# A change to a kernel

A Trainium2 kernel in raw Bass. Each change is traced through the code before it is run; then its result is given, and at the end why.

## The inputs

From the reference program:

~~~python
D_MODEL = 1024
BATCH = 1
SEQ = 256
DEPTH = 2
HEAD_DIM = 64
D_MIX = D_MODEL
A_WIDTH = D_MIX // 4
A_GROUPS = A_WIDTH // HEAD_DIM
CHUNK = 128
B_WIDTH = D_MIX // 2
B_HEADS = B_WIDTH // HEAD_DIM
DILATED_PATTERNS = ((128, 1), (512, 4), (2048, 16))
C_WIDTH = D_MIX - A_WIDTH - B_WIDTH
C_HEADS = C_WIDTH // HEAD_DIM
RET_CHUNK = 128
ROPE_BASE = 10000.0
IN_COLS = 2 * A_WIDTH + 3 * B_WIDTH + 4 * C_WIDTH
N_GROUPS = 4
EXPERTS_PER_GROUP = 4
N_EXPERTS = N_GROUPS * EXPERTS_PER_GROUP
TOP_K_INNER = 2
EXPERT_HIDDEN = D_MODEL // 2
EPS = 1e-6
kernel_name = 'hybrid_gmlp_dilated_retention_hmoe'
_drawn_inputs = setup_inputs
def setup_inputs(seed: int = 0) -> dict:
    key = jax.random.key(seed)
    ks = jax.random.split(key, 20)
    L, D = DEPTH, D_MODEL
    def nrm(k, shape, scale):
        return scale * jax.random.normal(k, shape, jnp.float32)
    return {
        'x': nrm(ks[0], (BATCH, SEQ, D), 1.0),
        'norm1': 1.0 + nrm(ks[1], (L, D), 0.05),
        'w_in': nrm(ks[2], (L, D, IN_COLS), D ** -0.5),
        'a_ln_g': 1.0 + nrm(ks[3], (L, A_WIDTH), 0.05),
        'a_ln_b': nrm(ks[4], (L, A_WIDTH), 0.02),
        'a_ws': nrm(ks[5], (L, A_GROUPS, CHUNK, CHUNK), CHUNK ** -0.5),
        'a_bs': 1.0 + nrm(ks[6], (L, A_GROUPS, CHUNK), 0.1),
        'ret_gn': 1.0 + nrm(ks[7], (L, C_WIDTH), 0.05),
        'w_out': nrm(ks[8], (L, D_MIX, D), D_MIX ** -0.5),
        'norm2': 1.0 + nrm(ks[9], (L, D), 0.05),
        'router_g': nrm(ks[10], (L, D, N_GROUPS), D ** -0.5),
        'router_gb': nrm(ks[11], (L, N_GROUPS), 0.01),
        'router_e': nrm(ks[12], (L, D, N_EXPERTS), D ** -0.5),
        'router_eb': nrm(ks[13], (L, N_EXPERTS), 0.01),
        'w_gate': nrm(ks[14], (L, N_EXPERTS, D, EXPERT_HIDDEN), D ** -0.5),
        'w_up': nrm(ks[15], (L, N_EXPERTS, D, EXPERT_HIDDEN), D ** -0.5),
        'w_down': nrm(ks[16], (L, N_EXPERTS, EXPERT_HIDDEN, D), EXPERT_HIDDEN ** -0.5),
        'final_norm': 1.0 + nrm(ks[17], (D,), 0.05),
    }
def setup_inputs(seed=0):
    import zlib
    import numpy as np
    out = dict(_drawn_inputs(seed))
    spreads = {}
    factors = {'a_ln_b': 4.402, 'router_gb': 2.902}
    for name, (base, spread) in spreads.items():
        noise = np.random.default_rng([zlib.crc32(name.encode()), seed]).standard_normal(out[name].shape)
        drawn = base * np.exp(spread * noise) if base else spread * noise
        out[name] = jnp.asarray(drawn.astype(out[name].dtype))
    for name, factor in factors.items():
        out[name] = (out[name] * factor).astype(out[name].dtype)
    return out
~~~

## The kernel

This version passes the check below. Parts that the changes do not touch are left out, as marked.

~~~python
import numpy as np
import concourse.bass as bass
from concourse import mybir
from contextlib import ExitStack
F32 = mybir.dt.float32
F32R = mybir.dt.float32r
I32 = mybir.dt.int32
ALU = mybir.AluOpType
ACT = mybir.ActivationFunctionType
AX = mybir.AxisListType
P = 128
D = 1024
SEQ = 256
DEPTH = 2
T = SEQ // P
DC = D // P
HD = 64
COLS = 512
HID = D // 2
HC = HID // P
A_W, B_W, C_W = D // 4, D // 2, D // 4
GROUPS, PER_GROUP = 4, 4
# ... lines 23 to 28 stand in the diff
ROOT_MAGIC = float(0x5f3759df)
CONST_PARTS = [("ident", P), ("ones", P), ("logc", 3 * P), ("decay", 4 * 2 * P), ("cos", SEQ), ("sin", SEQ), ("swap", P),
# ... lines 31 to 35 left out
CONST_COLS = _n
# ... lines 37 to 66 left out
    put("slot", np.tile(1 + np.arange(SLOTS), (P, 1)))
# ... lines 68 to 70 left out
class Signal:
    def __init__(self, sem, turn, start=0):
# ... lines 73 to 78 stand in the diff
    with ctx:
        ctx.enter_context(nc.allow_non_contiguous_dma("small parameters"))
        def sb(name, shape, dt=F32):
            return ctx.enter_context(nc.sbuf_tensor(name, shape, dt))
        def signal(name, turn, start=0):
            return Signal(ctx.enter_context(nc.semaphore(name)), turn, start)
        def settle(eng):
            eng.sem_inc(settled.sem)
        def over(name, shape, offset):
            return nc.alloc_sbuf_tensor_at(name, shape, F32R, offset=offset)
        gate_b = sb("gate_b", [P, 2 * DC * HID])
        gate_a = sb("gate_a", [P, 2, DC, HID])
        gate_w = [gate_b.rearrange("p (e c n) -> p e c n", e=2, c=DC), gate_a]
        gate_a_at = nc.sbuf_base - 4 * 2 * DC * HID
        hT_parts = [over(f"hT_part{k}", [P, DC, SEQ], gate_a_at + 4 * k * DC * SEQ) for k in range(2)]
        piece_hi = [over("piece_hi0", [P, DC, COLS], gate_a_at + 4 * 2 * DC * SEQ)]
        up_w = sb("up_w", [P, 2, DC, HID])
        down_w = sb("down_w", [P, 2, HC, D])
        down_at = nc.sbuf_base - 4 * 2 * HC * D
        piece_lo = [over(f"piece_lo{s}", [P, DC, COLS], down_at + 4 * s * DC * COLS) for s in range(2)]
# ... lines 99 to 109 stand in the diff
            at += cols
            return gate_b[:, at - cols:at]
        qkb = shared(8 * SEQ).rearrange("p (c t) -> p c t", c=8)
        vb = shared(T * B_W).rearrange("p (t n) -> p t n", t=T)
# ... lines 114 to 127 stand in the diff
        bs = sb("bs", [P, 4])
        gain1 = sb("gain1", [P, DC])
        gain2 = sb("gain2", [P, DC])
# ... lines 131 to 134 left out
        rstd = sb("rstd", [P, 8])
# ... lines 136 to 151 left out
        more = sb("more", [P, 3])
# ... lines 153 to 166 stand in the diff
            return const[:, a:b]
        x_loaded, ident_loaded, const_loaded = [signal(n, 16) for n in ("x_loaded", "ident_loaded", "const_loaded")]
        gain1_loaded, ws_loaded = signal("gain1_loaded", 16), signal("ws_loaded", 16)
        mix_params_loaded, route_params_loaded = signal("mix_params_loaded", 16 * 4), signal("route_params_loaded", 16 * 5)
# ... lines 171 to 189 left out
        inner_ready, decayed = signal("inner_ready", 1), signal("decayed", 1)
        retained = signal("retained", 1)
        gelu_arg, gelu_exp, gelu_rec = [signal(n, 1) for n in ("gelu_arg", "gelu_exp", "gelu_rec")]
        gelu_done, ln_scaled, vn_ready = signal("gelu_done", 1), signal("ln_scaled", 1), signal("vn_ready", 1)
# ... lines 194 to 215 stand in the diff
        final_loaded = signal("final_loaded", 16)
# ... lines 217 to 222 left out
        PIECE_BANK = (0, 2, 0, 2, 0, 0)
# ... lines 224 to 233 left out
        @block.sync
# ... lines 235 to 242 stand in the diff
                        sp.wait_ge(downed.sem, downed.at(first, 0))
                    else:
                        sp.wait_ge(projected.sem, projected.at(l, j - 1))
                    settle(sp)
                    sp.dma_start(piece[s], src).then_inc(piece_loaded[s].sem, 16)
                def load_halves(dst, src, loaded, used, g, q, back=0, halves=(0, 1), experts=(0, 1)):
                    for b in halves:
                        if used is not None:
                            sp.wait_ge(used.sem, used.at(g, b + 1 - back * used.turn))
                            settle(sp)
                        if dst is up_w:
                            sp.dma_start(dst[:, :, 4 * b:4 * b + 4, :], src[bass.ds(q, 1), :, :, 4 * b:4 * b + 4, :]
# ... lines 255 to 261 stand in the diff
                            sp.dma_start(dst[:, e, part[0], part[1]], src[bass.ds(q, 1), :, e, part[0], part[1]]
                                         .rearrange("q p c n -> (q p) c n")).then_inc(loaded[b].sem, 16)
# ... lines 264 to 309 left out
        def _(pool):
            def load_mix_params(l):
                row = lambda a: a[bass.ds(l, 1), :]
                pool.dma_start(gain1[:], norm1[bass.ds(l, 1)].rearrange("l (p c) -> (l p) c", c=DC)).then_inc(gain1_loaded.sem, 16)
                pool.dma_start(ws[:], a_ws[bass.ds(l, 1)].rearrange("l g t s -> (l t) g s")).then_inc(ws_loaded.sem, 16)
                for dst, src in [
                        (bs[:], a_bs[bass.ds(l, 1)].rearrange("l g t -> (l t) g")),
                        (ln_g[:], row(a_ln_g).to_broadcast([P, A_W])),
                        (ln_b[:], row(a_ln_b).to_broadcast([P, A_W])),
# ... lines 319 to 325 stand in the diff
                    ins.then_inc(g_step.sem, 1)
                    pool.wait_ge(g_step.sem, g_step.at(l, step[0]))
# ... lines 328 to 359 left out
                pool.tensor_tensor(sgate[:], sgate[:], gn_g[:].unsqueeze(1).to_broadcast([P, T, C_W]), ALU.mult).then_inc(sgate_ready.sem, 1)
                for b in range(2):
                    part = slice(None), slice(4 * b, 4 * b + 4)
# ... lines 363 to 384 stand in the diff
            def square(t, dst):
                act.activation(dst[:], x[:, t, :], ACT.Square, accum_out=sumsq[:, t:t + 1]).then_inc(squared.sem, 1)
            act.wait_ge(x_loaded.sem, 16)
# ... lines 388 to 394 stand in the diff
                    act.activation(hT[:, 4 * b:4 * b + 4, t * P:(t + 1) * P], psum[:, 4 + bank, :].rearrange("p (c t) -> p c t", c=4),
                                   ACT.Copy).then_inc(turn_copied_a.sem, 1)
# ... lines 397 to 441 left out
                for k in range(4):
                    act.wait_ge(turned.sem, turned.at(l, 5 + k))
                    act.activation(hT_parts[0][part_of(k)], psum[:, 4 + k, :].rearrange("p (c t) -> p c t", c=4),
                                   ACT.Copy).then_inc(hT_hi_ready.sem, 1)
                split_hi(7)
                for t in range(T):
                    act.wait_ge(x_mixed.sem, x_mixed.at(l, t + 1))
# ... lines 449 to 477 stand in the diff
            act.wait_ge(last_rstd.sem, 1)
# ... lines 479 to 493 stand in the diff
                            ins = pe.transpose(psum[:, 4 + 2 * t + b, (c % 4) * P:(c % 4 + 1) * P], src[:, t, c::DC], ident)
# ... lines 495 to 641 left out
                pe.matmul(psum[:, 1, 0:32], C("before"), asg[:].rearrange("p t e -> p (t e)"), start=True, stop=False)
# ... lines 643 to 708 stand in the diff
            def inverse_roots(m, link):
# ... lines 710 to 712 left out
                for n in range(3):
# ... lines 714 to 716 left out
                    if n < 2:
# ... lines 718 to 727 stand in the diff
            dve.wait_ge(x_loaded.sem, 16)
# ... lines 729 to 735 stand in the diff
                    ins.then_inc(v_step.sem, 1)
                    dve.wait_ge(v_step.sem, v_step.at(l, step[0]))
                def split_lo(j, b):
                    part = slice(None), slice(4 * b, 4 * b + 4)
# ... lines 740 to 761 left out
                def store_attention(k, bank):
                    link(V.reciprocal(rdenom[:, k, :], denom[:, k, :]))
                    dve.wait_ge(attended.sem, attended.at(l, k + 1))
                    dst = h[:, :, A_W:A_W + B_W].rearrange("p t (j e d) -> p t j e d", e=2, d=HD)[:, :, :, k, :]
# ... lines 766 to 798 stand in the diff
                link(inverse_roots(T, link))
                V.tensor_tensor(spread.rearrange("p (t q) -> p t q", t=T), C("ident").unsqueeze(1).to_broadcast([P, T, P]),
                                rstd[:, 0:T].unsqueeze(2).to_broadcast([P, T, P]), ALU.mult).then_inc(spread_ready.sem, 1)
                dve.wait_ge(gain1_loaded.sem, gain1_loaded.at(l, 16))
# ... lines 803 to 805 left out
                for c in range(DC):
                    for t in range(T):
                        ins = V.scalar_tensor_tensor(hT[:, c, t * P:(t + 1) * P],
# ... lines 809 to 815 stand in the diff
                copy_piece(BQ, qkb[:, 2:4, :].rearrange("p c t -> p (c t)"))
                dve.wait_ge(ws_turned.sem, ws_turned.at(l, 1))
                V.tensor_tensor(wsT[:], psum[:, 7, :].rearrange("p (g t) -> p g t", g=4),
                                C("causal").unsqueeze(1).to_broadcast([P, 4, P]), ALU.mult).then_inc(ws_masked.sem, 1)
# ... lines 820 to 898 left out
                for n in range(2):
                    for t in range(T):
                        dve.wait_ge(out_done.sem, out_done.at(l, n * T + t + 1))
                        xs = x[:, t, n * COLS:(n + 1) * COLS]
# ... lines 903 to 908 left out
# ... lines 909 to 914 stand in the diff
# ... lines 915 to 941 left out
                link(V.scalar_tensor_tensor(R["rank"], psum[:, 1, 0:32].rearrange("p (t e) -> p t e", t=T), 1.0, R["assign"],
                                            ALU.add, ALU.mult))
                def combine_weights():
                    dve.wait_ge(route_exps.sem, route_exps.at(l, 1))
                    V.tensor_scalar(R["e1"], R["e"], 1.0, None, ALU.add)
                    link(V.tensor_reduce(R["gsum"], R["gexp"], AX.X, ALU.add))
                    V.reciprocal(R["gw"], R["gsum"])
                    link(V.reciprocal(R["w1"], R["e1"]))
# ... lines 950 to 957 stand in the diff
                    V.tensor_copy(items[:, 0:1], last_f[:])
                    for k in range(3):
                        ins = V.tensor_scalar(more[:, k:k + 1], fullest[:], SLOTS * (k + 1) + 0.5, float(PAIRS), ALU.is_gt, ALU.mult)
                    link(ins)
# ... lines 962 to 1001 stand in the diff
                step[0] += 1
                ins.then_inc(v_last.sem, 1)
                dve.wait_ge(v_last.sem, step[0])
            dve.wait_ge(squared.sem, squared.at(DEPTH, 1))
            dve.wait_ge(summed.sem, summed.at(DEPTH, 1))
            link(V.tensor_scalar(meansq[:, 0:T], sumsq[:], 1.0 / D, EPS, ALU.mult, ALU.add))
# ... lines 1008 to 1014 stand in the diff
def kernel(**inputs):
# ... lines 1016 to 1019 left out
    for name in NAMES:
        a = np.ascontiguousarray(inputs[name])
        arrays[f"in_{name}"] = a
        args.append(nc.dram_tensor(f"in_{name}", a.shape, mybir.dt.from_np(a.dtype), kind="ExternalInput").ap())
    arrays["table"] = constant_table()
    args.append(nc.dram_tensor("table", (P, CONST_COLS), F32, kind="ExternalInput").ap())
    args.append(nc.dram_tensor("out", (1, SEQ, D), F32, kind="ExternalOutput").ap())
    hybrid_trunk(nc, *args)
    return run(nc, [arrays], core_ids=[0]).results[0]["out"]
~~~

## The check

Each version is built for the chip and then run in the instruction-level simulator with its race detector on. The run must end, and the outputs must be finite and agree with the reference within bounds. A version can fail by a data race, a semaphore race, a deadlock, NaN or inf, wrong values, a read of memory that it has not written, or a refusal by the build. The simulator fills memory that was never written with NaN and refuses most reads of bytes that still belong to an earlier tile.

## Change 1, to the kernel above

~~~diff
--- before.py
+++ after.py
@@ -23,6 +23,8 @@
 EXPERTS = GROUPS * PER_GROUP
 PAIRS = EXPERTS // 2
 SLOTS = P // 2
+GROUP = 4
+GROUP_SLOTS = GROUP * P
 ROUTE = GROUPS + EXPERTS
 EPS = 1e-6
 NEG = -1e30
@@ -73,6 +75,10 @@
         self.sem, self.turn, self.start = sem, turn, start
     def at(self, i, k):
         return i * self.turn + (k + self.start)
+    def item(self, g0, i, k):
+        return g0 * self.turn + (i * self.turn + k + self.start)
+    def group(self, g0, q, k):
+        return (g0 >> 2) * self.turn + (q * self.turn + k + self.start)
 def hybrid_trunk(nc, x_in, norm1, w_in, a_ln_g, a_ln_b, a_ws, a_bs, ret_gn, w_out, norm2, router_g, router_gb,
                  router_e, router_eb, w_gate, w_up, w_down, final_norm, table, out):
     ctx = ExitStack()
@@ -99,11 +105,15 @@
         piece = [down_w[:, s].rearrange("p c n -> p (c n)").rearrange("p (c n) -> p c n", c=DC) for s in range(2)]
         x = sb("x", [P, T, D])
         h = sb("h", [P, T, D])
+        x_hi = over("x_hi", [P, T, DC, P], nc.sbuf_base - 4 * T * D)
         hT = sb("hT", [P, DC, SEQ])
-        xT = sb("xT", [P, 2, DC, P])
-        piece_hi.append(over("piece_hi1", [P, DC, COLS], nc.sbuf_base - 4 * DC * (SEQ + 2 * P)))
+        sb("xT_rest", [P, DC, GROUP_SLOTS - SEQ])
+        xT = nc.alloc_sbuf_tensor_at("xT", [P, DC, GROUP_SLOTS], F32, offset=nc.sbuf_base - 4 * DC * GROUP_SLOTS)
+        piece_hi.append(over("piece_hi1", [P, DC, COLS], nc.sbuf_base - 4 * DC * GROUP_SLOTS))
         const = sb("const", [P, CONST_COLS])
         za = sb("za", [P, T, 2 * A_W])
+        vgc = sb("vgc", [P, T, 2 * C_W])
+        x_lo = over("x_lo", [P, T, DC, P], nc.sbuf_base - 4 * T * D)
         at = 0
         def shared(cols):
             nonlocal at
@@ -114,14 +124,17 @@
         qkc = shared(4 * SEQ).rearrange("p (c t) -> p c t", c=4)
         rot = shared(4 * SEQ).rearrange("p (c t) -> p c t", c=4)
         probsT = shared(2 * 12 * P).rearrange("p (k b j t) -> p k b j t", k=2, b=3, j=4)
-        vgc = sb("vgc", [P, T, 2 * C_W])
         scores = sb("scores", [P, 4, 3 * P])
+        y_lo = over("y_lo", [P, D], nc.sbuf_base - 4 * D)
         work0 = sb("work0", [P, D])
         work1 = sb("work1", [P, D])
+        y_hi = over("y_hi", [P, D], nc.sbuf_base - 4 * D)
         work2 = sb("work2", [P, C_W * T])
+        pickT = over("pickT", [P, 2, T, P], nc.sbuf_base - 4 * C_W * T)
+        ws = sb("ws", [P, 4, P])
         sgate = sb("sgate", [P, T, C_W])
-        ws = sb("ws", [P, 4, P])
         wsT = sb("wsT", [P, 4, P])
+        pick = over("pick", [P, T, 2 * GROUP, SLOTS], nc.sbuf_base - 4 * T * GROUP_SLOTS)
         ln_g = sb("ln_g", [P, A_W])
         ln_b = sb("ln_b", [P, A_W])
         gn_g = sb("gn_g", [P, C_W])
@@ -153,14 +166,13 @@
         more_sum = sb("more_sum", [P, 1])
         last_f = sb("last_f", [P, 1])
         items = sb("items", [P, 2], I32)
-        pick = wsT.rearrange("p g t -> p (g t)").rearrange("p (o t e s) -> p o t e s", o=2, t=T, e=2)
-        pickw = sgate.rearrange("p t n -> p (t n)").rearrange("p (o t e s) -> p o t e s", o=2, t=T, e=2)
-        pickT = work2.rearrange("p (o t s) -> p o t s", o=2, t=T)
+        token_scales = sb("token_scales", [P, T, EXPERTS, 2])
+        rstd_sq = sb("rstd_sq", [P, T])
+        slot_scales = sb("slot_scales", [P, 2, 2])
         spread = work2[:, 0:SEQ]
         rstd_row = work2[:, SEQ:2 * SEQ]
         he, sig = work0[:, 0:HID], work0[:, HID:2 * HID]
         heT = scores.rearrange("p j s -> p (j s)")[:, 0:HID].rearrange("p (c s) -> p c s", c=HC)
-        y = work1
         psum = ctx.enter_context(nc.psum_tensor("psum", [P, 8, 512], F32))
         def C(name):
             a, b = CONST_AT[name]
@@ -194,22 +206,27 @@
         silu_exp, silu_rec, sgate_ready = [signal(n, 1) for n in ("silu_exp", "silu_rec", "sgate_ready")]
         spatial_done = signal("spatial_done", 1)
         out_done = signal("out_done", 2 * T)
-        rstd_ready, tokens_ready = signal("rstd_ready", 1), signal("tokens_ready", 1)
+        rstd_ready = signal("rstd_ready", 1)
+        x_hi_ready, x_lo_ready = signal("x_hi_ready", T), signal("x_lo_ready", T)
         routed, route_args, route_exps = signal("routed", 1), signal("route_args", 1), signal("route_exps", 1)
         assigned, ranked, items_ready = signal("assigned", 1), signal("ranked", 2), signal("items_ready", 1)
-        range_zeroed = signal("range_zeroed", 1)
+        range_zeroed, last_zeroed = signal("range_zeroed", 1), signal("last_zeroed", 1)
         settled = signal("settled", 0)
-        picked, gathered, xT_ready = signal("picked", 2), signal("gathered", 2), signal("xT_ready", 2)
-        pick_turned, pickT_ready, v_pick = signal("pick_turned", 1), signal("pickT_ready", 1), signal("v_pick", 3)
+        picked, ranks_cut = signal("picked", T), signal("ranks_cut", 1)
+        gathered, xT_ready = signal("gathered", DC), signal("xT_ready", DC)
+        pick_turned, pickT_ready = signal("pick_turned", 1, 1), signal("pickT_ready", 1)
+        scales_ready = signal("scales_ready", 1)
         gate_loaded = [[signal(f"gate_loaded{o}{b}", 32) for b in range(2)] for o in range(2)]
         up_loaded = [signal(f"up_loaded{b}", 16) for b in range(2)]
         down_loaded = [signal(f"down_loaded{b}", 32) for b in range(2)]
-        gated, upped, gate_exp = signal("gated", 2, 8), signal("upped", 2, 8), signal("gate_exp", 1)
+        gated, upped, gate_tanh = signal("gated", 2, 8), signal("upped", 2, 8), signal("gate_tanh", 1)
+        gate_open = signal("gate_open", 1)
         he_ready, he_turned, heT_ready = signal("he_ready", 1), signal("he_turned", 1), signal("heT_ready", 1)
-        downed, y_ready = signal("downed", 2, 8), signal("y_ready", 2)
+        downed, y_summed = signal("downed", 2, 8), signal("y_summed", 1)
+        y_hi_ready, y_lo_ready = signal("y_hi_ready", 2), signal("y_lo_ready", 2, 2)
         scattered, x_added = signal("scattered", 4), signal("x_added", 4, 2)
-        VSTEPS, VITEM, GSTEPS = 107, 3, 4
-        v_step, v_item = signal("v_step", VSTEPS), signal("v_item", VITEM)
+        VSTEPS, GSTEPS = 108, 4
+        v_step = signal("v_step", VSTEPS)
         v_last, g_step = signal("v_last", 0), signal("g_step", GSTEPS)
         gained, last_rstd = signal("gained", 1), signal("last_rstd", 1)
         out_ready, out_stored = [signal(f"out_ready{t}", 1) for t in range(T)], [signal(f"out_stored{t}", 16) for t in range(T)]
@@ -235,8 +252,8 @@
         def _(sp):
             sp.dma_start(x[:], x_in.rearrange("b (t p) d -> p (b t) d", p=P)).then_inc(x_loaded.sem, 16)
             sp.wait_ge(range_zeroed.sem, 1)
-            with sp.Fori(0, DEPTH) as l:
-                first = sp.value_load(items[0:1, 1:2], min_val=0, max_val=4 * PAIRS * DEPTH)
+            for l in range(DEPTH):
+                first = 0 if l == 0 else sp.value_load(items[0:1, 1:2], min_val=0, max_val=4 * PAIRS * DEPTH)
                 def load_piece(j, src):
                     s = j % 2
                     if j < 2:
@@ -255,7 +272,7 @@
                                          .rearrange("q p e c n -> (q p) e c n")).then_inc(loaded[b].sem, 16)
                             continue
                         if dst is down_w:
-                            part = slice(None), slice(b * COLS, (b + 1) * COLS)
+                            part = slice(2 * b, 2 * b + 2), slice(None)
                         else:
                             part = slice(4 * b, 4 * b + 4), slice(None)
                         for e in experts:
@@ -319,7 +336,7 @@
                         (gn_g[:], row(ret_gn).to_broadcast([P, C_W]))]:
                     pool.dma_start(dst, src).then_inc(mix_params_loaded.sem, 16)
             load_mix_params(0)
-            with pool.Fori(0, DEPTH) as l:
+            for l in range(DEPTH):
                 step = [0]
                 def link(ins):
                     step[0] += 1
@@ -363,22 +380,15 @@
                     pool.wait_ge(piece_hi_ready.sem, piece_hi_ready.at(l, 2 * SPLIT[6] + b + 1))
                     pool.tensor_tensor(piece_lo[0][part], piece[0][part], piece_hi[HI_BUFFER[6]][part].bitcast(F32),
                                        ALU.subtract).then_inc(piece6_split.sem, 1)
+                if l == DEPTH - 1:
+                    break
                 pool.wait_ge(turned.sem, turned.at(l, 8))
-                pool.wait_ge(rstd_ready.sem, rstd_ready.at(l, 1))
-                settle(pool)
-                for t in range(T):
-                    ins = pool.tensor_scalar(h[:, t, :], x[:, t, :], rstd[:, t:t + 1], None, ALU.mult)
-                ins.then_inc(tokens_ready.sem, 1)
-                load_mix_params(pool.snap((l + 1) & (DEPTH - 1)))
-                assert step[0] == GSTEPS, ("GSTEPS", step[0])
-            pool.wait_ge(mix_params_loaded.sem, 16 * 4 * (DEPTH + 1))
-            pool.wait_ge(gain1_loaded.sem, 16 * (DEPTH + 1))
-            pool.wait_ge(ws_loaded.sem, 16 * (DEPTH + 1))
-            pool.dma_start(za.rearrange("p t n -> p (t n)"),
-                           final_norm.rearrange("(a n) -> a n", a=1).to_broadcast([P, D])).then_inc(final_loaded.sem, 16)
+                load_mix_params(l + 1)
+            pool.wait_ge(decayed.sem, decayed.at(DEPTH - 1, 1))
+            pool.dma_start(C("decay"), final_norm.rearrange("(a n) -> a n", a=1).to_broadcast([P, D])).then_inc(final_loaded.sem, 16)
             pool.wait_ge(final_loaded.sem, 16)
             pool.wait_ge(summed.sem, DEPTH + 1)
-            pool.tensor_tensor(work1[:], x[:, 0, :], za.rearrange("p t n -> p (t n)"), ALU.mult).then_inc(gained.sem, 1)
+            pool.tensor_tensor(work1[:], x[:, 0, :], C("decay"), ALU.mult).then_inc(gained.sem, 1)
         @block.scalar
         def _(act):
             act.dma_start(const[:, 0:CONST_FIRST], table[:, 0:CONST_FIRST]).then_inc(ident_loaded.sem, 16)
@@ -388,7 +398,7 @@
             square(0, work0)
             act.wait_ge(piece_loaded[0].sem, 16)
             act.dma_start(const[:, CONST_FIRST:], table[:, CONST_FIRST:]).then_inc(const_loaded.sem, 16)
-            with act.Fori(0, DEPTH) as l:
+            for l in range(DEPTH):
                 def copy_turned(bank, count):
                     t, b = bank // 2, bank % 2
                     act.wait_ge(turned.sem, turned.at(l, count))
@@ -449,29 +459,43 @@
                     square(t, (work0, work1)[t])
                     copy_turned(2 * t, 9 + 2 * t)
                     copy_turned(2 * t + 1, 10 + 2 * t)
+                    act.activation(x_hi[:, t], x[:, t, :].rearrange("p (q c) -> p c q", c=DC), ACT.Copy).then_inc(x_hi_ready.sem, 1)
                 act.wait_ge(route_args.sem, route_args.at(l, 1))
                 act.activation(r["gexp"][:], r["gsh"][:], ACT.Exp)
                 act.activation(r["e"][:], r["d"][:], ACT.Exp).then_inc(route_exps.sem, 1)
-                def copy_pick(n, o):
-                    act.wait_ge(pick_turned.sem, pick_turned.at(n, 1))
-                    act.activation(pickT[:, o].rearrange("p t n -> p (t n)"), psum[:, 6, 0:SEQ], ACT.Copy).then_inc(pickT_ready.sem, 1)
-                act.wait_ge(items_ready.sem, items_ready.at(l, 1))
-                settle(act)
-                first = act.value_load(items[0:1, 0:1], min_val=0, max_val=4 * PAIRS * DEPTH)
+                first = 0 if l == 0 else act.value_load(items[0:1, 0:1], min_val=0, max_val=4 * PAIRS * DEPTH)
+                last = act.alloc_register(f"act_last{l}")
+                def copy_pick(g0, i):
+                    act.wait_ge(pick_turned.sem, pick_turned.item(g0, i, 1))
+                    act.activation(slot_scales[:, i % 2, :], psum[:, 5, 0:2], ACT.Copy)
+                    act.activation(pickT[:, i % 2].rearrange("p t n -> p (t n)"), psum[:, 4, 0:SEQ], ACT.Copy).then_inc(pickT_ready.sem, 1)
+                def copy_tokens(g0, q):
+                    for c in range(DC):
+                        act.wait_ge(gathered.sem, gathered.group(g0, q, c + 1))
+                        act.activation(xT[:, c, :], psum[:, 4 + c % 2, :], ACT.Copy, scale=gain2[:, c:c + 1]).then_inc(xT_ready.sem, 1)
+                def item(g0, i):
+                    act.wait_ge(pickT_ready.sem, pickT_ready.item(g0, i, 1))
+                    act.wait_ge(gated.sem, gated.item(g0, i, 2))
+                    act.activation(sig, psum[:, 0, :], ACT.Tanh, scale=slot_scales[:, i % 2, 0:1]).then_inc(gate_tanh.sem, 1)
+                    act.wait_ge(he_turned.sem, he_turned.item(g0, i, 1))
+                    act.activation(heT.rearrange("p c n -> p (c n)"), psum[:, 0, :], ACT.Copy).then_inc(heT_ready.sem, 1)
+                    if i == GROUP - 1:
+                        copy_tokens(g0, 1)
+                    if i < PAIRS - 1:
+                        copy_pick(g0, i + 1)
+                    for n, summed_up in ((0, y_summed.item(g0, i, 1)), (1, downed.item(g0, i, 2))):
+                        act.wait_ge((y_summed, downed)[n].sem, summed_up)
+                        act.activation(y_hi[:, n * COLS:(n + 1) * COLS], psum[:, 2 + n, :], ACT.Copy).then_inc(y_hi_ready.sem, 1)
+                act.reg_mov(last, 4 * PAIRS * DEPTH)
+                with act.Fori(first, last, PAIRS) as g0:
+                    copy_tokens(g0, 0)
+                    copy_pick(g0, 0)
+                    for i in range(PAIRS):
+                        item(g0, i)
+                        if i == 0:
+                            act.wait_ge(items_ready.sem, items_ready.at(l, 1))
+                            act.reg_load(last, items[0:1, 1:2])
                 last = act.value_load(items[0:1, 1:2], min_val=PAIRS, max_val=4 * PAIRS * DEPTH)
-                copy_pick(first + l, 0)
-                def item(g, o):
-                    act.wait_ge(gated.sem, gated.at(g, 2))
-                    act.activation(sig, psum[:, 0, :], ACT.Exp, scale=-1.0).then_inc(gate_exp.sem, 1)
-                    act.wait_ge(he_turned.sem, he_turned.at(g, 1))
-                    act.activation(heT.rearrange("p c n -> p (c n)"), psum[:, 0, :], ACT.Copy).then_inc(heT_ready.sem, 1)
-                    copy_pick(g + l + 1, 1 - o)
-                    for n in range(2):
-                        act.wait_ge(downed.sem, downed.at(g, n + 1))
-                        act.activation(y[:, n * COLS:(n + 1) * COLS], psum[:, 2 + n, :], ACT.Copy).then_inc(y_ready.sem, 1)
-                with act.Fori(first, last, 2) as g0:
-                    for o in range(2):
-                        item(act.snap(g0 + o), o)
                 act.wait_ge(x_added.sem, x_added.at(last, -1))
                 square(0, work0)
             act.wait_ge(gained.sem, 1)
@@ -479,15 +503,15 @@
             act.activation(h[:, 0, :], work1[:], ACT.Copy, scale=rstd[:, 0:1]).then_inc(out_ready[0].sem, 1)
         @block.tensor
         def _(pe):
-            for used in (gated, upped, downed):
+            for used in (gated, upped, downed, pick_turned):
                 for _ in range(used.start):
                     pe.nop().then_inc(used.sem, 1)
             ident = C("ident")
             pe.wait_ge(ident_loaded.sem, 16)
             pe.wait_ge(x_loaded.sem, 16)
             pe.wait_ge(range_zeroed.sem, 1)
-            with pe.Fori(0, DEPTH) as l:
-                prev = pe.value_load(items[0:1, 1:2], min_val=0, max_val=4 * PAIRS * DEPTH)
+            for l in range(DEPTH):
+                prev = 0 if l == 0 else pe.value_load(items[0:1, 1:2], min_val=0, max_val=4 * PAIRS * DEPTH)
                 def turn(src, t):
                     for b in range(2):
                         for c in range(4 * b, 4 * b + 4):
@@ -643,66 +667,95 @@
                 pe.matmul(psum[:, 1, 16:32], C("ones"), asg[:, 0, :], start=False, stop=True).then_inc(ranked.sem, 1)
                 pe.matmul(psum[:, 2, 0:EXPERTS], C("ones"), asg[:, 0, :], start=True, stop=False)
                 pe.matmul(psum[:, 2, 0:EXPERTS], C("ones"), asg[:, 1, :], start=False, stop=True).then_inc(ranked.sem, 1)
-                pe.wait_ge(tokens_ready.sem, tokens_ready.at(l, 1))
-                def gather(n, o, b):
-                    for c in range(4 * b, 4 * b + 4):
+                pe.wait_ge(x_hi_ready.sem, x_hi_ready.at(l, T))
+                last = pe.alloc_register(f"pe_last{l}")
+                def gather(g0, q):
+                    for c in range(DC):
+                        if c >= 2:
+                            pe.wait_ge(xT_ready.sem, xT_ready.group(g0, q, c - 1))
                         for t in range(T):
-                            ins = pe.matmul(psum[:, 4 + b, (c % 4) * P:(c % 4 + 1) * P], h[:, t, c::DC],
-                                            pick[:, o, t].rearrange("p e s -> p (e s)"), start=(t == 0), stop=(t == T - 1))
-                    ins.then_inc(gathered.sem, 1)
-                def turn_pick(n, o):
-                    pe.wait_ge(picked.sem, picked.at(n, 2))
+                            if c == 0:
+                                pe.wait_ge(picked.sem, picked.group(g0, q + l, t + 1))
+                                pe.wait_ge(x_lo_ready.sem, x_lo_ready.at(l, t + 1))
+                            for part in (x_hi, x_lo):
+                                ins = pe.matmul(psum[:, 4 + c % 2, :], part[:, t, c, :], pick[:, t].rearrange("p e s -> p (e s)"),
+                                                start=(t == 0 and part is x_hi), stop=(t == T - 1 and part is x_lo))
+                        ins.then_inc(gathered.sem, 1)
+                def turn_pick(g0, i):
+                    k = 2 * (i % GROUP)
                     for t in range(T):
-                        ins = pe.transpose(psum[:, 6, t * P:(t + 1) * P], pickw[:, o, t].rearrange("p e s -> p (e s)"), ident)
+                        pe.transpose(psum[:, 4, t * P:(t + 1) * P], pick[:, t, k:k + 2].rearrange("p e s -> p (e s)").bitcast(F32), ident)
+                    for e in range(2):
+                        for t in range(T):
+                            ins = pe.matmul(psum[e * SLOTS:(e + 1) * SLOTS, 5, 0:2], pick[:, t, k + e].bitcast(F32),
+                                            token_scales[:, t, 2 * i + e, :], start=(t == 0), stop=(t == T - 1))
                     ins.then_inc(pick_turned.sem, 1)
-                def item(g, u, o):
-                    for bank, w, loaded, turn_of, done in ((0, gate_w[o], gate_loaded[o], u, gated), (1, up_w, up_loaded, g, upped)):
+                def scatter(g0, i):
+                    for n in range(2):
+                        pe.wait_ge(y_hi_ready.sem, y_hi_ready.item(g0, i, n + 1))
+                        pe.wait_ge(y_lo_ready.sem, y_lo_ready.item(g0, i, n + 1))
+                        for t in range(T):
+                            pe.wait_ge(x_added.sem, x_added.item(g0, i, 2 * n + t - 1))
+                            for part in (y_hi, y_lo):
+                                ins = pe.matmul(psum[:, 6 + t, :], pickT[:, i % 2, t, :], part[:, n * COLS:(n + 1) * COLS],
+                                                start=(part is y_hi), stop=(part is y_lo))
+                            ins.then_inc(scattered.sem, 1)
+                def item(g0, i):
+                    o = i % 2
+                    halves = (g0 >> 1) + i // 2
+                    for bank, w, loaded, turn_of, done in ((0, gate_w[o], gate_loaded[o], halves, gated), (1, up_w, up_loaded, g0 + i, upped)):
                         for c in range(DC):
+                            if bank == 0 and i % GROUP == 0:
+                                pe.wait_ge(xT_ready.sem, xT_ready.group(g0, i // GROUP, c + 1))
                             if c % 4 == 0:
-                                if bank == 0:
-                                    pe.wait_ge(xT_ready.sem, xT_ready.at(g + l, c // 4 + 1))
                                 pe.wait_ge(loaded[c // 4].sem, loaded[c // 4].at(turn_of, loaded[0].turn))
                             for e in range(2):
-                                ins = pe.matmul(psum[e * SLOTS:(e + 1) * SLOTS, bank, :], xT[:, o, c, e * SLOTS:(e + 1) * SLOTS],
+                                k = (i % GROUP) * P + e * SLOTS
+                                ins = pe.matmul(psum[e * SLOTS:(e + 1) * SLOTS, bank, :], xT[:, c, k:k + SLOTS],
                                                 w[:, e, c, :], start=(c == 0), stop=(c == DC - 1))
                             if c % 4 == 3:
                                 ins.then_inc(done.sem, 1)
-                    n = g + l + 1
-                    pe.wait_ge(picked.sem, picked.at(n, 1))
-                    gather(n, 1 - o, 0)
-                    pe.wait_ge(he_ready.sem, he_ready.at(g, 1))
+                    if i > 0:
+                        scatter(g0, i - 1)
+                    pe.wait_ge(he_ready.sem, he_ready.item(g0, i, 1))
                     for c in range(HC):
                         ins = pe.transpose(psum[:, 0, c * P:(c + 1) * P], he[:, c::HC], ident)
                     ins.then_inc(he_turned.sem, 1)
-                    gather(n, 1 - o, 1)
-                    pe.wait_ge(x_added.sem, x_added.at(g, 0))
-                    turn_pick(n, 1 - o)
-                    pe.wait_ge(heT_ready.sem, heT_ready.at(g, 1))
-                    for n2 in range(2):
-                        pe.wait_ge(down_loaded[n2].sem, down_loaded[n2].at(g, 32))
-                        for c in range(HC):
-                            for e in range(2):
-                                ins = pe.matmul(psum[e * SLOTS:(e + 1) * SLOTS, 2 + n2, :], heT[:, c, e * SLOTS:(e + 1) * SLOTS],
-                                                down_w[:, e, c, n2 * COLS:(n2 + 1) * COLS], start=(c == 0), stop=(c == HC - 1))
-                        ins.then_inc(downed.sem, 1)
-                    pe.wait_ge(pickT_ready.sem, pickT_ready.at(n, 1))
-                    for n2 in range(2):
-                        pe.wait_ge(y_ready.sem, y_ready.at(g, n2 + 1))
-                        for t in range(T):
-                            pe.wait_ge(x_added.sem, x_added.at(g, 2 * n2 + t - 1))
-                            pe.matmul(psum[:, 6 + t, :], pickT[:, o, t, :], y[:, n2 * COLS:(n2 + 1) * COLS],
-                                      start=True, stop=True).then_inc(scattered.sem, 1)
-                pe.wait_ge(picked.sem, picked.at(prev + l, 1))
-                gather(None, 0, 0)
-                gather(None, 0, 1)
-                pe.wait_ge(items_ready.sem, items_ready.at(l, 1))
-                settle(pe)
-                last = pe.value_load(items[0:1, 1:2], min_val=PAIRS, max_val=4 * PAIRS * DEPTH)
-                turn_pick(prev + l, 0)
-                with pe.Fori(prev, last, 2) as g0:
-                    u = pe.snap(g0 >> 1)
-                    item(g0, u, 0)
-                    item(pe.snap(g0 + 1), u, 1)
+                    if i == GROUP - 1:
+                        pe.wait_ge(pickT_ready.sem, pickT_ready.item(g0, i, 1))
+                        gather(g0, 1)
+                    if i < PAIRS - 1:
+                        if (i + 1) % GROUP == 0:
+                            pe.wait_ge(xT_ready.sem, xT_ready.group(g0, 1, DC))
+                        else:
+                            pe.wait_ge(pickT_ready.sem, pickT_ready.item(g0, i, 1))
+                        turn_pick(g0, i + 1)
+                    pe.wait_ge(heT_ready.sem, heT_ready.item(g0, i, 1))
+                    for b in range(2):
+                        pe.wait_ge(down_loaded[b].sem, down_loaded[b].at(g0 + i, 32))
+                        for n in range(2):
+                            if b == 0:
+                                pe.wait_ge(y_lo_ready.sem, y_lo_ready.item(g0, i, n - 1))
+                            for c in range(2 * b, 2 * b + 2):
+                                for e in range(2):
+                                    ins = pe.matmul(psum[e * SLOTS:(e + 1) * SLOTS, 2 + n, :], heT[:, c, e * SLOTS:(e + 1) * SLOTS],
+                                                    down_w[:, e, c, n * COLS:(n + 1) * COLS], start=(c == 0), stop=(c == HC - 1))
+                            if n == 1:
+                                ins.then_inc(downed.sem, 1)
+                            elif b == 1:
+                                ins.then_inc(y_summed.sem, 1)
+                pe.reg_mov(last, 4 * PAIRS * DEPTH)
+                with pe.Fori(prev, last, PAIRS) as g0:
+                    gather(g0, 0)
+                    pe.wait_ge(scales_ready.sem, scales_ready.at(l, 1))
+                    pe.wait_ge(xT_ready.sem, xT_ready.group(g0, 0, DC))
+                    turn_pick(g0, 0)
+                    for i in range(PAIRS):
+                        item(g0, i)
+                        if i == 0:
+                            pe.wait_ge(items_ready.sem, items_ready.at(l, 1))
+                            pe.reg_load(last, items[0:1, 1:2])
+                    scatter(g0, PAIRS - 1)
         @block.vector
         def _(dve):
             V = nc.vector
@@ -718,10 +771,13 @@
                         link(ins)
                     y0 = rstd[:, 0:m]
                 return ins
-            V.memset(last_f[:], 0.0).then_inc(v_item.sem, 1)
+            V.memset(last_f[:], 0.0).then_inc(last_zeroed.sem, 1)
             V.memset(items[:], 0).then_inc(range_zeroed.sem, 1)
+            dve.wait_ge(last_zeroed.sem, 1)
             for k in range(x_added.start):
                 V.memset(more[:, k:k + 1], 0.0).then_inc(x_added.sem, 1)
+            for k in range(y_lo_ready.start):
+                V.memset(rstd_sq[:, k:k + 1], 0.0).then_inc(y_lo_ready.sem, 1)
             def square():
                 V.tensor_tensor_reduce(out=h[:, 1, :], in0=x[:, 1, :], in1=x[:, 1, :], scale=1.0, scalar=0.0,
                                        op0=ALU.mult, op1=ALU.add, accum_out=sumsq[:, 1:2]).then_inc(summed.sem, 1)
@@ -729,7 +785,7 @@
             square()
             dve.wait_ge(ident_loaded.sem, 16)
             dve.wait_ge(range_zeroed.sem, 1)
-            with dve.Fori(0, DEPTH) as l:
+            for l in range(DEPTH):
                 step = [0]
                 def link(ins):
                     step[0] += 1
@@ -766,33 +822,17 @@
                     V.tensor_tensor(dst, psum[:, bank, :].rearrange("p (t j d) -> p t j d", t=T, j=4),
                                     rdenom[:, k, :].rearrange("p (t j) -> p t j", t=T).unsqueeze(3).to_broadcast([P, T, 4, HD]),
                                     ALU.mult).then_inc(attn_stored.sem, 1)
-                def pick_next(n, col, o, between=None):
-                    def plink(k, ins):
-                        ins.then_inc(v_pick.sem, 1)
-                        dve.wait_ge(v_pick.sem, v_pick.at(n, k))
-                    cols = slice(0, 2) if isinstance(col, int) else bass.ds(col, 2)
+                def pick_group(g0, q):
+                    cols = slice(2 * GROUP * q, 2 * GROUP * (q + 1))
+                    dve.wait_ge(pick_turned.sem, pick_turned.item(g0, GROUP * q, 0))
                     for t in range(T):
-                        ins = V.tensor_tensor(pick[:, o, t], C("slot").unsqueeze(1).to_broadcast([P, 2, SLOTS]),
-                                              r["rank"][:, t, cols].unsqueeze(2).to_broadcast([P, 2, SLOTS]), ALU.is_equal)
-                        if t == 0:
-                            plink(1, ins)
-                    ins.then_inc(picked.sem, 1)
-                    dve.wait_ge(picked.sem, picked.at(n, 1))
-                    if between is not None:
-                        between()
-                    for t in range(T):
-                        ins = V.tensor_tensor(pickw[:, o, t], pick[:, o, t],
-                                              r["cw"][:, t, cols].unsqueeze(2).to_broadcast([P, 2, SLOTS]), ALU.mult)
-                        if t == 0:
-                            plink(2, ins)
-                    ins.then_inc(picked.sem, 1)
-                    rk = r["rank"][:, :, cols]
-                    plink(3, V.tensor_scalar(rk, rk, -float(SLOTS), None, ALU.add))
-                def copy_tokens(n, o):
-                    for b in range(2):
-                        dve.wait_ge(gathered.sem, gathered.at(n, b + 1))
-                        V.tensor_tensor(xT[:, o, 4 * b:4 * b + 4, :], psum[:, 4 + b, :].rearrange("p (c s) -> p c s", c=4),
-                                        gain2[:, 4 * b:4 * b + 4].unsqueeze(2).to_broadcast([P, 4, P]), ALU.mult).then_inc(xT_ready.sem, 1)
+                        V.tensor_tensor(pick[:, t], C("slot").unsqueeze(1).to_broadcast([P, 2 * GROUP, SLOTS]),
+                                        r["rank"][:, t, cols].unsqueeze(2).to_broadcast([P, 2 * GROUP, SLOTS]), ALU.is_equal).then_inc(picked.sem, 1)
+                def cut_ranks(g0, q):
+                    rk = r["rank"][:, :, 2 * GROUP * q:2 * GROUP * (q + 1)]
+                    dve.wait_ge(picked.sem, picked.group(g0, q + l, T))
+                    V.tensor_scalar(rk, rk, -float(SLOTS), None, ALU.add).then_inc(ranks_cut.sem, 1)
+                    dve.wait_ge(ranks_cut.sem, ranks_cut.group(g0, q + l, 1))
                 dve.wait_ge(squared.sem, squared.at(l, 1))
                 dve.wait_ge(summed.sem, summed.at(l, 1))
                 link(V.tensor_scalar(meansq[:, 0:T], sumsq[:], 1.0 / D, EPS, ALU.mult, ALU.add))
@@ -809,7 +849,7 @@
                                                      psum[:, 4 + 2 * t + c // 4, (c % 4) * P:(c % 4 + 1) * P], gain1[:, c:c + 1],
                                                      rstd_row[:, t * P:(t + 1) * P], ALU.mult, ALU.mult)
                     ins.then_inc(turn_copied_d.sem, 1)
-                prev = dve.value_load(items[0:1, 1:2], min_val=0, max_val=4 * PAIRS * DEPTH)
+                prev = 0 if l == 0 else dve.value_load(items[0:1, 1:2], min_val=0, max_val=4 * PAIRS * DEPTH)
                 dve.wait_ge(const_loaded.sem, 16)
                 dve.wait_ge(hT_hi_ready.sem, hT_hi_ready.at(l, 1))
                 V.tensor_tensor(hT_parts[1][:], hT[:], hT_parts[0][:].bitcast(F32), ALU.subtract).then_inc(hT_split.sem, 1)
@@ -909,6 +949,11 @@
                 link(V.tensor_scalar(meansq[:, 0:T], sumsq[:], 1.0 / D, EPS, ALU.mult, ALU.add))
                 inverse_roots(T, link).then_inc(rstd_ready.sem, 1)
                 dve.wait_ge(rstd_ready.sem, rstd_ready.at(l, 1))
+                def split_x(t):
+                    dve.wait_ge(x_hi_ready.sem, x_hi_ready.at(l, t + 1))
+                    V.tensor_tensor(x_lo[:, t], x[:, t, :].rearrange("p (q c) -> p c q", c=DC), x_hi[:, t].bitcast(F32),
+                                    ALU.subtract).then_inc(x_lo_ready.sem, 1)
+                split_x(0)
                 dve.wait_ge(routed.sem, routed.at(l, 1))
                 R = {k: t[:] for k, t in r.items()}
                 def both(op):
@@ -950,8 +995,12 @@
                     link(V.tensor_tensor(R["w1"], R["w1"], R["gw"], ALU.mult))
                     V.tensor_tensor(R["cw"], R["oh1"], r["w1"][:].to_broadcast([P, T, EXPERTS]), ALU.mult)
                     link(V.tensor_tensor(R["w2"], R["w1"], R["e"], ALU.mult))
+                    V.tensor_scalar(token_scales[:, :, :, 0], rstd[:, 0:T].unsqueeze(2).to_broadcast([P, T, EXPERTS]), 0.5, None, ALU.mult)
+                    link(V.scalar_tensor_tensor(rstd_sq[:], rstd[:, 0:T], 0.5, rstd[:, 0:T], ALU.mult, ALU.mult))
                     link(V.tensor_tensor(R["t1"], R["oh2"], r["w2"][:].to_broadcast([P, T, EXPERTS]), ALU.mult))
                     link(V.tensor_tensor(R["cw"], R["cw"], R["t1"], ALU.add))
+                    V.tensor_tensor(token_scales[:, :, :, 1], R["cw"], rstd_sq[:].unsqueeze(2).to_broadcast([P, T, EXPERTS]),
+                                    ALU.mult).then_inc(scales_ready.sem, 1)
                 def count_items():
                     dve.wait_ge(ranked.sem, ranked.at(l, 2))
                     link(V.tensor_reduce(fullest[:], psum[:, 2, 0:EXPERTS], AX.X, ALU.max))
@@ -962,40 +1011,44 @@
                     link(V.tensor_reduce(more_sum[:], more[:], AX.X, ALU.add))
                     link(V.scalar_tensor_tensor(last_f[:], last_f[:], float(PAIRS), more_sum[:], ALU.add, ALU.add))
                     V.tensor_copy(items[:, 1:2], last_f[:]).then_inc(items_ready.sem, 1)
-                def after_pick():
-                    count_items()
-                    combine_weights()
-                pick_next(prev + l, 0, 0, after_pick)
+                def add_items(g0, i):
+                    for n in range(2):
+                        for t in range(T):
+                            k = 2 * n + t
+                            dve.wait_ge(scattered.sem, scattered.item(g0, i, k + 1))
+                            xs = x[:, t, n * COLS:(n + 1) * COLS]
+                            V.tensor_tensor(xs, psum[:, 6 + t, :], xs, ALU.add).then_inc(x_added.sem, 1)
+                def item(g0, i):
+                    dve.wait_ge(gate_tanh.sem, gate_tanh.item(g0, i, 1))
+                    V.scalar_tensor_tensor(sig, sig, 1.0, psum[:, 0, :], ALU.add, ALU.mult).then_inc(gate_open.sem, 1)
+                    dve.wait_ge(gate_open.sem, gate_open.item(g0, i, 1))
+                    dve.wait_ge(upped.sem, upped.item(g0, i, 2))
+                    V.scalar_tensor_tensor(he, sig, slot_scales[:, i % 2, 1:2], psum[:, 1, :], ALU.mult, ALU.mult).then_inc(he_ready.sem, 1)
+                    if i > 0:
+                        add_items(g0, i - 1)
+                    if i == GROUP - 2:
+                        pick_group(g0, 1)
+                        cut_ranks(g0, 1)
+                    for n in range(2):
+                        dve.wait_ge(y_hi_ready.sem, y_hi_ready.item(g0, i, n + 1))
+                        ys = slice(n * COLS, (n + 1) * COLS)
+                        V.tensor_tensor(y_lo[:, ys], psum[:, 2 + n, :], y_hi[:, ys].bitcast(F32), ALU.subtract).then_inc(y_lo_ready.sem, 1)
+                pick_group(prev, 0)
+                split_x(1)
+                count_items()
+                cut_ranks(prev, 0)
+                combine_weights()
                 assert step[0] == VSTEPS, ("VSTEPS", step[0])
-                copy_tokens(prev + l, 0)
                 dve.wait_ge(items_ready.sem, items_ready.at(l, 1))
                 settle(dve)
                 last = dve.value_load(items[0:1, 1:2], min_val=PAIRS, max_val=4 * PAIRS * DEPTH)
-                def item(g, o):
-                    istep = [0]
-                    def ilink(ins):
-                        istep[0] += 1
-                        ins.then_inc(v_item.sem, 1)
-                        dve.wait_ge(v_item.sem, v_item.at(g, istep[0] + 1))
-                    pick_next(g + l + 1, dve.snap(((g + 1) & (PAIRS - 1)) * 2), 1 - o)
-                    dve.wait_ge(gate_exp.sem, gate_exp.at(g, 1))
-                    ilink(V.tensor_scalar(sig, sig, 1.0, None, ALU.add))
-                    ilink(V.reciprocal(sig, sig))
-                    ilink(V.tensor_tensor(sig, sig, psum[:, 0, :], ALU.mult))
-                    dve.wait_ge(upped.sem, upped.at(g, 2))
-                    V.tensor_tensor(he, sig, psum[:, 1, :], ALU.mult).then_inc(he_ready.sem, 1)
-                    copy_tokens(g + l + 1, 1 - o)
-                    for n in range(2):
-                        for t in range(T):
-                            k = 2 * n + t
-                            dve.wait_ge(scattered.sem, scattered.at(g, k + 1))
-                            xs = x[:, t, n * COLS:(n + 1) * COLS]
-                            V.tensor_tensor(xs, psum[:, 6 + t, :], xs, ALU.add).then_inc(x_added.sem, 1)
-                    dve.wait_ge(x_added.sem, x_added.at(g, 4))
-                    assert istep[0] == VITEM, ("VITEM", istep[0])
-                with dve.Fori(prev, last, 2) as g0:
-                    for o in range(2):
-                        item(dve.snap(g0 + o), o)
+                with dve.Fori(prev, last, PAIRS) as g0:
+                    for i in range(PAIRS):
+                        item(g0, i)
+                    pick_group(g0 + PAIRS, 0)
+                    cut_ranks(g0 + PAIRS, 0)
+                    add_items(g0, PAIRS - 1)
+                dve.wait_ge(x_added.sem, x_added.at(last, -1))
                 square()
             step = [0]
             def link(ins):
@@ -1008,7 +1061,7 @@
             inverse_roots(T, link).then_inc(last_rstd.sem, 1)
             dve.wait_ge(last_rstd.sem, 1)
             dve.wait_ge(final_loaded.sem, 16)
-            V.scalar_tensor_tensor(h[:, 1, :], x[:, 1, :], rstd[:, 1:2], za.rearrange("p t n -> p (t n)"),
+            V.scalar_tensor_tensor(h[:, 1, :], x[:, 1, :], rstd[:, 1:2], C("decay"),
                                    ALU.mult, ALU.mult).then_inc(out_ready[1].sem, 1)
 NAMES = ["x", "norm1", "w_in", "a_ln_g", "a_ln_b", "a_ws", "a_bs", "ret_gn", "w_out", "norm2", "router_g", "router_gb",
          "router_e", "router_eb", "w_gate", "w_up", "w_down", "final_norm"]
~~~

### Trace

1. Hunks in order.
- Constants GROUP=4 and GROUP_SLOTS=512; `Signal.item` and `Signal.group`.
- Overlays: `x_hi` on h, `xT` on hT plus `xT_rest`, `x_lo` on za and vgc, `y_lo` in scores, `y_hi` on work1, `pickT` on work2, `pick` on sgate and wsT. New small tiles `token_scales`, `rstd_sq`, `slot_scales`.
- Semaphores: `pick_turned` starts at 1, `y_lo_ready` at 2; `tokens_ready` and `v_item` are removed; VSTEPS becomes 108.
- SP: unrolled layers; down_w halves split by hidden chunk.
- Pool: token scaling removed; final_norm goes into `C("decay")`.
- ScalarE: x_hi copies, grouped token copies, Tanh, y_hi, a loop with a register bound, and `first` read at a new place.
- TensorE: grouped gather into banks 4 and 5, turned picks, delayed scatter into banks 6 and 7.
- VectorE: split_x, grouped picks, scales, y_lo, delayed adds; final norm from decay.

2. Overlay sizes, in words per partition. h is 2*1024 = x_hi 2*8*128. za is 1024 and vgc 1024, so x_lo's 2048 fits. hT 8*256 plus rest 8*256 gives xT 8*512. scores is 1536; y_lo takes words 512 to 1535 while heT takes 0 to 511. work1 is 1024 = y_hi. work2 is 512 = pickT 2*2*128. sgate 512 plus wsT 512 gives pick 2*8*64. The reorder of `ws` and `sgate` is what makes the last sum contiguous. All fit.

3. Does a group gather overwrite xT in use? `copy_tokens(g0, 1)` runs in ScalarE's item 3 and waits on `gathered`. TensorE issues `gather(g0, 1)` after item 3's gate and up matmuls, and the Trainium skill's TensorE page states that matmuls start and complete in program order. Closed.

4. Banks 4 and 5. At c=2 the gather waits `xT_ready.group(g0, q, 1)`, so bank 4's c=0 copy is done. Before `gather(g0, 1)` TensorE waits `pickT_ready.item(g0, 3, 1)` = g0+4, reached by `copy_pick(g0, 3)`, whose slot_scales copy of bank 5 precedes it on ScalarE. `turn_pick(g0, 4)` waits `xT_ready.group(g0, 1, DC)`. The next trip's gather follows `scatter(g0, 7)`, which waits a y_hi issued after `copy_pick(g0, 7)`. Closed.

5. pick reuse. In trip g0, item 2 of VectorE waits `pick_turned.item(g0, 4, 0)` = g0+5. One nop plus g0 earlier items plus items 0 to 3 give g0+5, and TensorE makes turn 3 within its item 2. No cycle. The prefetch `pick_group(g0 + PAIRS, 0)` waits g0+9, meaning all eight items are turned. Picked indices run (prev>>2)+l, then +1, then +2; the next layer begins with l+1, which skips exactly the unused prefetch. Closed.

6. y path. For item i, TensorE waits `y_lo_ready.item(g0, i, n - 1)`. With g0=0, i=1, n=0 that is 2-1+2 = 3: two memsets and item 0's first half. So bank 2 is free. y_hi is rewritten after y_summed of item i, and `scatter(g0, i - 1)` precedes that on TensorE. ScalarE reads bank 2 before VectorE does, through y_hi_ready. Closed.

7. Scatter. For k=2n+t the wait is 4(g0+i)+k+1, meaning the add two before it is done, the same bank 6+t. For i=0, k=0 it is 1, met by the memsets on `more`. Closed.

8. Arithmetic. Column 0 is 0.5*rstd and column 1 is cw*0.5*rstd². (tanh(rg/2)+1)*g*u*cw*0.5*r² equals cw*silu(rg)*(ru). Correct. The he operand takes one PSUM tensor plus a pointer scalar, which is legal.

9. Range registers. Who writes `items` before each read? VectorE's `count_items` in layer l does `V.tensor_copy(items[:, 0:1], last_f[:])` with the old last_f, and later `V.tensor_copy(items[:, 1:2], last_f[:]).then_inc(items_ready.sem, 1)`. So column 1 holds the end of the range and column 0 its start, both filled within layer l.
SP, TensorE and VectorE take layer 1's start from column 1: `pe.value_load(items[0:1, 1:2], ...)`. That is layer 0's end, written once and already awaited by each in layer 0 or through later dependencies. Good.

10. ScalarE differs: `first = 0 if l == 0 else act.value_load(items[0:1, 0:1], ...)`. The old code had `act.wait_ge(items_ready.sem, items_ready.at(l, 1))` and a settle before this read; both lines are removed and the wait now sits inside the loop, after `item(g0, 0)`. Does an earlier wait cover it? The nearest are `route_args.at(l, 1)` and the x_mixed and turned waits. VectorE signals route_args before the exps; its `count_items` comes after `pick_group(prev, 0)`, `split_x(1)` and `ranked.at(l, 2)`. No semaphore that ScalarE has waited on is incremented after layer 1's write of column 0. The reverse order is also absent: count_items waits on `ranked`, and split_x on `x_hi_ready`, both of which can be met before the load. The `route_exps` wait is later, in combine_weights. The read and the write of items[0, 0] are therefore unordered.

11. Values. In layer 0, last_f was memset to 0, so column 0 received 0. In layer 1 the correct start is layer 0's end, at least 8. An early read returns 0. ScalarE then enters its loop at g0=0 while the others begin at prev. `gathered.group(0, 0, 1)` = 1 was met in layer 0, so `copy_tokens` reads bank 4 and writes xT at once, unordered with layer 1's gather writes to that bank. That is a second unordered access following from the first. Layer 0 is clean because `first` is the constant 0.

12. Remaining places. decay is overwritten after `decayed.at(DEPTH - 1, 1)`. The bound `last` is a raw register reloaded in item 0 on ScalarE and TensorE; how Fori reads it is not printed, so nothing rests on it. down_w halves match: b=0 covers chunks 0 and 1, and `downed` rises once after each b. Closed.

13. Weighing. Buffers and counts hold; the fault is the ScalarE load of column 0 in layer 1 without the items_ready wait. It races with VectorE's write on every schedule. A stale 0 would also bring wrong data or surplus counts later, but the unordered access is met first. The forecast is a data race.

Verdict before the run: it fails with a data race (chance of passing: 6 in 100).

### Result

The version failed with a data race.

~~~text
RaceCondition: Single-core race (core 0)
READ(x) without proper synchronization with prior op WRITE(x) which is DVE instruction #259, but this READ is only synchronized with DVE instructions through #258.
Prior Instruction I-5352 : DVE TensorTensor wait:S[scattered]>=R[DVE_tmp_5349] out=[dt.float32@x_set+1536:[[2048, 128], [1, 512]]] in=[dt.float32@psum_set+3584:[[4096, 128], [1, 512]], dt.float32@x_set+1536:[[2048, 128], [1, 512]]] op=AluOpType.add  update:S[x_added]++1
Current Instruction I-5360 : DVE TENSOR_TENSOR_REDUCE wait:S[x_added]>=R[DVE_tmp_5357] out=[dt.float32@h_set+1024:[[2048, 128], [1, 1024]], dt.float32@sumsq_set+1:[[2, 128], [1, 1]]] in=[dt.float32@x_set+1024:[[2048, 128], [1, 1024]], dt.float32@x_set+1024:[[2048, 128], [1, 1024]], 0, 1] isa_opcode=174 verify=True op_name=TENSOR_TENSOR_REDUCE rd1_en=True subdim=0 shape=CustomDveShape.TTSS imm2=0.0 row=1 perf_max=0 stateful=False 
~~~

## Trying a fix

The message names VectorE's closing `square()`: it reads `x[:, 1, :]` while synchronized only through DVE #258; the add into x at offset 1536 is #259. That add is `add_items` with n=1, t=1. `x_added` has turn 4 and start 2, so all adds through `last` give 4*last+2; the change's new wait, `x_added.at(last, -1)`, gives 4*last+1. ScalarE's identical count suffices because it squares only t=0. VectorE must wait for `at(last, 0)`. Steps 10 and 11 also name a real slip, which this message does not show: ScalarE loads column 0 with neither order nor the right value assured. Column 1, read at the layer's top, already holds layer 0's awaited end, and VectorE rewrites it only after later ScalarE signals, such as `x_hi_ready`.

~~~diff
--- before.py
+++ after.py
@@ -400,4 +400,5 @@
             act.dma_start(const[:, CONST_FIRST:], table[:, CONST_FIRST:]).then_inc(const_loaded.sem, 16)
             for l in range(DEPTH):
+                first = 0 if l == 0 else act.value_load(items[0:1, 1:2], min_val=0, max_val=4 * PAIRS * DEPTH)
                 def copy_turned(bank, count):
                     t, b = bank // 2, bank % 2
@@ -464,5 +465,4 @@
                 act.activation(r["gexp"][:], r["gsh"][:], ACT.Exp)
                 act.activation(r["e"][:], r["d"][:], ACT.Exp).then_inc(route_exps.sem, 1)
-                first = 0 if l == 0 else act.value_load(items[0:1, 0:1], min_val=0, max_val=4 * PAIRS * DEPTH)
                 last = act.alloc_register(f"act_last{l}")
                 def copy_pick(g0, i):
@@ -1049,5 +1049,5 @@
                     cut_ranks(g0 + PAIRS, 0)
                     add_items(g0, PAIRS - 1)
-                dve.wait_ge(x_added.sem, x_added.at(last, -1))
+                dve.wait_ge(x_added.sem, x_added.at(last, 0))
                 square()
             step = [0]
~~~

The count 4*last+2 is reached exactly by the last add, so `square()` follows every write of x and cannot deadlock. ScalarE's moved load matches TensorE's load at the top of the layer and follows the `items_ready` wait of layer 0. No semaphore total changes. The remaining risk is a later fault in layer 1 or the final norm that the first race hid, or the register living across more code; both weigh less than the two mended faults. Chance of passing: 80 in 100.

The patched version passed the check.

The pass confirms that the two mends together satisfy the check; it was not run on a chip. The `at(last, 0)` wait cures the race that the first run reported. It adds one needed count and gives up no part of the change. Moving ScalarE's load cures the slip of step 10 by the printed lines, but no run tested that hunk alone. No further printed place needs this mend.

## Why change 1 failed

The Trainium skill's VectorE page decides it: the DRAIN does not make a same-engine read-after-write safe, so queue order on VectorE does not cover the last add. Before the change each item ended with `dve.wait_ge(x_added.sem, x_added.at(g, 4))`, which waited for every add. Harm on a chip is unclear: the square reads 512 columns of the row before it reaches the unwaited half.

The trace in hindsight. The trace forecast a data race but for another cause: steps 10 and 13 decided it on ScalarE's load of `items[0:1, 0:1]`, and the wait before `square()` was never tested.

Step 11 is false: "Layer 0 is clean because `first` is the constant 0". That constant does not touch layer 0's closing wait, which is one short.

Step 13 is false twice. "Buffers and counts hold": that count does not. "the fault is the ScalarE load of column 0 in layer 1 without the items_ready wait": the run reports the wait before `square()`, and layer 0's square precedes layer 1's load.

The load fault follows from the printed lines, but no run shows it: the message names the other race, and the patched version mends both at once.

To carry over. When a change removes a per-item completion wait and leaves a loop-end wait, recompute that wait with the semaphore's start and turn against the total increments, and check which half of the buffer the last uncounted write touches, even on the same VectorE queue.
